# A change to a kernel

A Trainium2 kernel in raw Bass. Each change is traced through the code before it is run; then its result is given, and at the end why.

## The inputs

From the reference program:

~~~python
D_MODEL = 1024
BATCH = 1
SEQ = 1024
DEPTH = 1
CTX_LEN = 256
GRID_W = 64
D_MIX = D_MODEL
W_A = D_MIX // 4
W_B = D_MIX // 4
W_C = D_MIX // 4
W_D = D_MIX - W_A - W_B - W_C
MLSTM_HEADS = 4
MLSTM_HD = W_A // MLSTM_HEADS
MLSTM_CHUNK = 64
SGU_GROUPS = 4
SGU_GD = W_B // SGU_GROUPS
SGU_CHUNK = 128
CONV_WIDTH = 31
CONV_PAD = CONV_WIDTH // 2
S5_P = 16
S5_GROUPS = W_D // S5_P
S5_N = 64
D_FF = -(-8 * D_MODEL // (3 * 256)) * 256
ALPHA = (2 * DEPTH) ** 0.25
BETA = (8 * DEPTH) ** -0.25
LN_EPS = 1e-5
OFF_B = 4 * W_A + 4 * MLSTM_HEADS
OFF_C = OFF_B + 2 * W_B
OFF_D = OFF_C + 2 * W_C
P_IN = OFF_D + W_D
_first_inputs = first_inputs
_narrow_inputs = first_inputs
EPS = 1e-6
CONV_WIDTH_2 = 4
MIX_WIDTH = 2 * D_MODEL
ATT_HEAD_DIM = 64
ATT_WIDTH = MIX_WIDTH // 4
ATT_HEADS = ATT_WIDTH // ATT_HEAD_DIM
Q_BLOCK = 128
SSD_HEAD_DIM = 64
SSD_WIDTH = MIX_WIDTH // 2
SSD_HEADS = SSD_WIDTH // SSD_HEAD_DIM
SSD_GROUPS = 2
SSD_STATE = 128
SSD_CHUNK = 128
DT_MIN = 0.001
def setup_inputs(seed=0):
    out = dict(first_inputs(seed))
    for name, value in second_inputs(seed + 1).items():
        if name != "x":
            out[name + "_2"] = value
    return out
def setup_inputs(seed=0):
    import zlib
    import numpy as np
    out = dict(_drawn_inputs(seed))
    spreads = {}
    factors = {'s5_glu_b': 8.0,
     'norm_g_2': 6.458,
     'q_norm_g_2': 8.0,
     'k_norm_g_2': 8.0,
     'forget_b_2': 8.0,
     'ssd_conv_b_2': 64.0,
     'ssd_dt_bias_2': 2.919,
     'ssd_d_2': 200.0,
     'ssd_norm_g_2': 47.361,
     'lru_conv_b_2': 8.0,
     'lru_w_a_2': 6.585,
     'lru_b_a_2': 200.0,
     'lru_w_x_2': 3.319,
     'lru_b_x_2': 64.0}
    for name, (base, spread) in spreads.items():
        noise = np.random.default_rng([zlib.crc32(name.encode()), seed]).standard_normal(out[name].shape)
        drawn = base * np.exp(spread * noise) if base else spread * noise
        out[name] = jnp.asarray(drawn.astype(out[name].dtype))
    for name, factor in factors.items():
        out[name] = (out[name] * factor).astype(out[name].dtype)
    return out
~~~

## The kernel

This version passes the check below. Parts that the changes do not touch are left out, as marked.

~~~python
import math
from contextlib import ExitStack, contextmanager
import concourse.bass as bass
from concourse import mybir
P = 128
F32 = mybir.dt.float32
ALU = mybir.AluOpType
ACT = mybir.ActivationFunctionType
AX = mybir.AxisListType.X
PSB = 512
D = 1024
KT = D // P
T = 1024
NT = T // P
HALF = 512
# ... lines 16 to 34 left out
EPS = 1e-6
ATT_W, ATT_H, ATT_HD = 512, 8, 64
SSD_W, SSD_H, SSD_P, SSD_G, SSD_N, SSD_C = 1024, 16, 64, 2, 128, 128
# ... lines 38 to 60 left out
    def view(self, at, *shape, parts=P):
        n = math.prod(shape)
        assert at + n <= self.size, (at, shape)
        if at < X0:
            assert at + n <= X0
            v = self.t[0:parts, at:at + n]
        else:
            v = self.work[0:parts, at - X0:at - X0 + n]
        if len(shape) == 2:
            v = v.rearrange("p (a b) -> p a b", b=shape[1])
        elif len(shape) == 3:
            v = v.rearrange("p (a b c) -> p a b c", b=shape[1], c=shape[2])
        return v
# ... lines 74 to 94 left out
M_WX = M_SC2 + 8
M_SMALL = M_WX + 32
# ... lines 97 to 160 left out
def rounded(nc, S, name, at, *shape):
    return nc.alloc_sbuf_tensor_at(name, [P, *shape], FR, offset=S.base + 4 * at)
def psum(nc, ctx, name, *shape):
    return ctx.enter_context(nc.psum_tensor(name, [P, *shape], F32))
def col(S, name, i=0, n=1, parts=slice(0, P)):
    at, _ = COL[name]
# ... lines 167 to 169 left out
def stage_constants(nc, I, S):
    with memory(S) as ctx:
        s = semaphores(nc, S, ctx, "c", "memset masks rows x0 x1 cin turned x_out h_out cols silu dve")
        m = semaphores(nc, S, ctx, "ca", "w0 w1 w2 w3 w4 w5 w6 w7 done rowc rowd turned zero pick")
        A = S.arena
# ... lines 175 to 198 left out
        with block_of(nc, S) as block:
# ... lines 200 to 218 left out
            def _(act):
                n = 0
                for p, pack in enumerate(PACKS):
                    at = 0
                    for name, k in pack:
# ... lines 224 to 228 left out
                        else:
                            flat = {1: "a -> a", 2: "a b -> (a b)", 3: "a b c -> (a b c)"}[len(a.shape)]
# ... lines 231 to 237 left out
                for j in range(3):
                    part = slice(32 * j, 32 * j + 2)
                    nc.scalar.activation(pick[part, :], S.ident[part, part], ACT.Copy).then_inc(m.pick, 1)
# ... lines 241 to 257 left out
            def _(pool):
                pool.memset(S.ident, 0.0).then_inc(s.memset, 1)
                for t in (S.ones, S.t_le, S.t_ge, S.t_lt, S.t_gt):
                    pool.memset(t, 1.0).then_inc(s.memset, 1)
                pool.memset(S.mean, 1.0 / D).then_inc(s.memset, 1)
# ... lines 263 to 270 left out
            def _(pe):
# ... lines 272 to 300 left out
                for p, pack in enumerate(PACKS):
                    k = sum(n for _, n in pack)
                    pe.transpose(ps[:, p, 0:k], rows[0:k, p, :], S.ident[0:k, 0:k]).then_inc(s.turned, 1)
# ... lines 304 to 320 left out
            def _(dve):
# ... lines 322 to 349 left out
                nc.vector.tensor_tensor(S.mod[:, 0:n, :], pt[:, 0:2 * n].rearrange("p (a b) -> p a b", b=2),
                                        S.cols[:, at:at + n].unsqueeze(2).broadcast_to([P, n, 2]), ALU.add).then_inc(s.dve, 1)
# ... lines 352 to 373 left out
def stage_mlstm(nc, I, S):
    A = S.arena
# ... lines 376 to 382 left out
    W = A.view(z, 4, 4 * P)
# ... lines 384 to 402 left out
    with memory(S) as ctx:
        s = semaphores(nc, S, ctx, "ml", "kt ktc vs st stc rows dd m0 m1 scores w ahead states intra inter scaled sum dve"
# ... lines 405 to 408 left out
        with block_of(nc, S) as block:
            @block.tensor
            def _(pe):
# ... lines 412 to 421 left out
                def out(i):
                    if i == 0:
                        pe.wait_ge(s.states, NT - 1)
                        pe.wait_ge(s.ahead, NT - 1)
                        pe.wait_ge(s.stc, NT + 1)
                    else:
                        pe.wait_ge(s.scaled, i)
                    for a in range(2):
                        for e in range(2):
                            mm = pe.matmul(pE[:, e, a * 2 * V1:(a + 1) * 2 * V1], S.z[part[e], a, i * P:(i + 1) * P],
                                           CS[part[e], i, a, :, :].rearrange("p d v -> p (d v)"), start=True, stop=True)
                    mm.then_inc(s.inter, 1)
                    if i:
                        pe.wait_ge(s.sum, i)
                    for d in range(2):
                        pe.wait_ge(s.w, 2 * i + d + 1)
                        for h in range(HEADS):
                            a, e = h // 2, h % 2
                            mm = pe.matmul(pI[:, e, (2 * a + d) * V1:(2 * a + d + 1) * V1],
                                           W[:, 2 * (i % 2) + d, (2 * e + a) * P:(2 * e + a + 1) * P],
                                           S.vt[:, i * HEADS + h, :], start=True, stop=True)
                    mm.then_inc(s.intra, 1)
# ... lines 444 to 467 left out
                mm.then_inc(s.st, 1)
                pe.wait_ge(s.ktc, 4)
                for i in range(NT):
# ... lines 471 to 479 left out
                    mm.then_inc(s.st, 1)
# ... lines 481 to 497 left out
            def _(pool):
                for n, i in enumerate(order):
                    if n >= 2:
                        pool.wait_ge(s.st, n - 1)
# ... lines 502 to 514 left out
            def _(act):
                def state(i):
                    act.wait_ge(s.st, i + 2)
                    nc.scalar.activation(PS[:, i, :, :, :].rearrange("p a d v -> p (a d v)"),
                                         pE[:, (i + 1) % 2, 0:4 * V1], ACT.Copy).then_inc(s.stc, 1)
                act.wait_ge(s.st, 1)
# ... lines 521 to 544 left out
                def root(r):
                    act.wait_ge(s.var, r + 1)
                    nc.scalar.activation(rs[:, r, :], rs[:, r, :], ACT.Sqrt).then_inc(s.root, 1)
# ... lines 548 to 554 left out
            def _(dve):
# ... lines 556 to 606 left out
                def norm(r):
                    dve.wait_ge(s.root, r + 1)
                    step(nc.vector.reciprocal(rs[:, r, :], rs[:, r, :]))
                    nc.vector.tensor_tensor(heads(r), heads(r), rs[:, r, :].unsqueeze(2).broadcast_to([P, 8, HD]), ALU.mult)\
                        .then_inc(s.normed, 1)
# ... lines 612 to 657 left out
def s5_views(S):
    A = S.arena
    V = Views()
    DT = 2 * KT
    NS = S5CC + S5C
    V.N_CA = 2 * DT * 9 * S5P
    V.CA0 = X0
    V.ca = [A.view(X0 + i * DT * 9 * S5P, DT, 9 * S5P) for i in range(2)]
    z = KC0 + DT * 9 * S5P
    V.pw = [A.view(z + i * DT * 9, 9, DT) for i in range(2)]
    z += 2 * DT * 9
    V.bb = [A.view(z + i * DT * S5P, DT, S5P) for i in range(2)]
    z += 2 * DT * S5P
    V.p = [A.view(z + i * DT, DT) for i in range(9)] + [A.view(WR0 + 10368 + i * DT, DT) for i in range(15)]
    assert z + 9 * DT <= SV0
    V.wv = [A.view(Z0 + i * 2048, DT, S5L * S5P) for i in range(2)]
    V.T = [A.view(SV0, S5G, P), A.view(X0 + V.N_CA, S5G, P)]
    V.Kb = A.view(U50, S5G, P)
    V.K = A.view(U5C0, S5G, P)
    V.wvT = [A.view(SV0 + i * 2048, DT, P) for i in range(2)]
    V.tab = [A.view(X0 + i * DT * NS, DT, NS) for i in range(2)]
    V.UT = A.view(X0 + 2 * DT * NS, S5G, S5C + 2 * S5CC)
    V.Uj = A.view(U50, 2, S5L * (S5C + 2 * S5CC)).rearrange("p m (j c) -> p m j c", j=S5L)
    V.st = [A.view(SV0 + i * DT * NS, DT, NS) for i in range(2)]
    V.ca_back = Z0 + 6 * T
    V.w_back = WR0 + 4 * T
    V.wv0 = A.view(V.w_back + 2176, 2, KT * P)
    V.Km = A.view(V.w_back + 2176 + 2048, S5G, P)
    V.yc = A.view(V.w_back + 2176, S5L, W_MIX)
    V.ys = A.view(V.w_back, 2, T)
    return V
def stage_front(nc, I, S):
    V = s5_views(S)
    A = S.arena
    DT, NS = 2 * KT, S5CC + S5C
# ... lines 693 to 726 left out
    at = SV0
# ... lines 728 to 745 left out
    st, mv, var = A.view(z, NT, 6), A.view(z + 48, NT, 2), A.view(z + 64, NT)
# ... lines 747 to 763 left out
    with memory(S) as ctx:
        s = semaphores(nc, S, ctx, "fr", "w0 w1 w2 w3 wt wd wk ws rows done free kept u ut h_d h_a wv0")
# ... lines 766 to 779 left out
        with block_of(nc, S) as block:
            @block.sync
            def _(sp):
# ... lines 783 to 795 left out
                sp.dma_start(S.kept[0], A.view(X0, TILE8)).then_inc(s.kept, 16)
# ... lines 797 to 835 left out
            def _(pe):
# ... lines 837 to 975 left out
                pe.transpose(pt[:, 64:64 + S5G], drow.rearrange("g j p -> g (j p)"),
                             S.ident[0:S5G, 0:S5G]).then_inc(p.turned, 1)
# ... lines 978 to 1014 left out
            def _(act):
# ... lines 1016 to 1038 left out
                for n, (_, _, rows, cols, kind, i) in enumerate(jobs):
# ... lines 1040 to 1064 left out
                    if n == 12:
                        for h in range(2):
                            act.wait_ge(c.root, h + 1)
                            nc.scalar.activation(rs[:, cut[h]], rs[:, cut[h]], ACT.Sqrt).then_inc(c.inverse, 1)
                    if n == 14:
                        act.wait_ge(g.root, 1)
                        nc.scalar.activation(var, var, ACT.Sqrt).then_inc(g.root, 1)
# ... lines 1072 to 1094 left out
            def _(dve):
# ... lines 1096 to 1124 left out
                def input_output_weights():
# ... lines 1126 to 1145 left out
                    dve.wait_ge(s.kept, 16)
# ... lines 1147 to 1384 left out
def stage_s5(nc, I, S):
    V = s5_views(S)
    A = S.arena
    DT = 2 * KT
    NS = S5CC + S5C
# ... lines 1390 to 1397 left out
    st = A.view(SV0, 2, DT, NS)
# ... lines 1399 to 1410 left out
    with memory(S) as ctx:
# ... lines 1412 to 1417 left out
        with block_of(nc, S) as block:
# ... lines 1419 to 1521 left out
            def _(act):
                act.wait_ge(m.zero, 3)
                for j in range(3):
                    part = slice(32 * j, 32 * j + 2)
                    nc.scalar.activation(pick[part, :], S.ident[part, part], ACT.Copy).then_inc(m.pick, 1)
# ... lines 1527 to 1555 left out
            def _(dve):
                done = 0
                for n in range(0, DT, 2):
                    way = slice(None) if n < KT else slice(None, None, -1)
                    tre = [tr[:, n + i, :][:, way].unsqueeze(1).broadcast_to([P, 2, NS]) for i in range(2)]
                    tim = [ti[:, n + i, :][:, way].unsqueeze(1).broadcast_to([P, 2, NS]) for i in range(2)]
# ... lines 1562 to 1581 left out
                    for i in range(2):
                        dve.wait_ge(s.dve, done + 2 + i + 1)
                        nc.vector.tensor_tensor(w[i], g[i], tim[i], ALU.mult)
                        nc.vector.tensor_tensor(st[:, :, n + i, :], g[i], tre[i], ALU.mult).then_inc(s.dve, 1)
                    for i in range(2):
                        dve.wait_ge(s.dve, done + 4 + i + 1)
                        nc.vector.tensor_tensor(st[:, 0, n + i, :], st[:, 0, n + i, :], w[i][:, 1, :], ALU.add)
                        c = nc.vector.tensor_tensor(st[:, 1, n + i, :], st[:, 1, n + i, :], w[i][:, 0, :], ALU.subtract)
# ... lines 1590 to 1611 left out
                chain(nc.vector.tensor_tensor(S.mod[:, a:a + n, :], pt[:, 0:2 * n].rearrange("p (a b) -> p a b", b=2),
                                              S.cols[:, at + a:at + a + n].unsqueeze(2).broadcast_to([P, n, 2]), ALU.add))
# ... lines 1614 to 1623 left out
XC0 = C0
ZS0 = XC0 + 12 * T
XT0 = ZS0 + NT * SSD_W
BT0 = XT0 + NT * SSD_W
YY0 = BT0 + NT * SSD_G * SSD_N
SM0 = XC0 + 22 * T + 6 * KT * P * 11 // 8 + 4 * HALF + 400
assert YY0 + 2048 <= SM0 and SM0 + 944 <= SIZE
# ... lines 1631 to 1636 left out
def stage_back(nc, I, S):
    here = lambda name, at, *shape: nc.alloc_sbuf_tensor_at(name, [P, *shape], F32, offset=S.base + 4 * at)
    h_part = S.first_half
    at = X0 + TILE8
    hid_part = rounded(nc, S, "hid_part", at, 2, FT, HALF)
    x_old = here("x_old", at, KT, T)
    y1_part = rounded(nc, S, "y1_part", at + TILE8, 2, KT, HALF)
    x_new = here("x_new", XC0 + 8 * T, KT, HALF)
    at += 2 * FT * HALF
    assert at == XC0 + 22 * T
    w_part = rounded(nc, S, "w_part", at, 2, 2, KH, P)
# ... lines 1648 to 1659 left out
    kept_in = S.kept[0].rearrange("p (k t) -> p k t", t=T)
    kept = S.kept[1].rearrange("p (k t) -> p k t", t=T)
# ... lines 1662 to 1681 left out
    with ExitStack() as ctx:
# ... lines 1683 to 1687 left out
        po, pn = others[:, 0:2, :], others[:, 2:4, :]
        next_part = SsdProjection(nc, I, S, ctx, pi, others, [w_raw[:, i].rearrange("p k c -> p (k c)") for i in range(2)],
                                  s.lo, s.used, s.hid_lo, sent)
        with nc.Block() as block:
            @block.sync
            def _(sp):
# ... lines 1694 to 1698 left out
                next_part.sync(sp)
            @block.gpsimd
            def _(pool):
# ... lines 1702 to 1705 left out
                for half in range(2):
                    for g in range(2):
                        pool.wait_ge(s.final, KT * half + 4 * g + 4)
                        pool.dma_start(kept[:, 4 * g:4 * g + 4, cut[half]],
                                       x_new[:, 4 * g:4 * g + 4, :] if half else r[:, 4 * g:4 * g + 4, cut[0]])\
# ... lines 1711 to 1716 stand in the diff
                    pe.wait_ge(s.lo, n + 1)
                    for k in range(kt):
                        if k == 4 and middle:
# ... lines 1720 to 1739 left out
                for half in range(2):
                    for m in range(WO):
# ... lines 1742 to 1753 left out
                        three(po[:, m % 2, :], n, KT, lambda b, k: y_part[half][:, b, k, :], True, True, middle)
                        if n == 10:
                            variance(0, range(3, 6))
                for half in range(2):
# ... lines 1758 to 1772 left out
                    for m in range(KT):
                        o = 2 * WO + KT * half + m
                        pe.wait_ge(s.out, o - 1)
                        for j in range(2):
# ... lines 1777 to 1779 left out
                            three(po[:, m % 2, :], first_of(half) + IN + 2 * m + j, KH,
# ... lines 1781 to 1783 left out
                next_part.first_half(pe, 0)
                variance(4, range(KT))
                next_part.first_half(pe, 1)
                next_part.first_half(pe, 2)
                variance(5, range(KT), 0)
                next_part.first_half(pe, 3)
                next_part.tensor(pe, s.rest)
            @block.scalar
            def _(act):
# ... lines 1793 to 1822 left out
                def root(g):
                    act.wait_ge(s.root, g + 1)
                    nc.scalar.activation(rs, rs, ACT.Sqrt).then_inc(s.sqrt, 1)
# ... lines 1826 to 1916 left out
            def _(dve):
# ... lines 1918 to 1953 left out
                def root(g, bank=1, eps=LN_EPS):
                    dve.wait_ge(s.var, VAR_MM[g + 1])
                    nc.vector.tensor_scalar(rs, pn[:, bank, :], 1.0 / D, eps, ALU.mult, ALU.add).then_inc(s.root, 1)
# ... lines 1957 to 1990 left out
                def out(half, m):
                    dve.wait_ge(s.x, KT * half + m + 1)
                    dve.wait_ge(s.used, first_of(half) + IN + 2 * m + 2)
                    nc.vector.scalar_tensor_tensor(out=r[:, m, cut[half]], in0=po[:, m % 2, :],
                                                   scalar=S.mod[:, m + 40, 0:1], in1=r[:, m, cut[half]],
                                                   op0=ALU.mult, op1=ALU.add).then_inc(s.out, 1)
# ... lines 1997 to 2025 left out
                for half in range(2):
                    base = first_of(half)
                    for p in range(FT + 1):
# ... lines 2029 to 2062 left out
                        if half and p == 18:
                            root(3, 0, EPS)
# ... lines 2065 to 2080 left out
                    if half:
                        next_part.lo(dve, 0)
# ... lines 2083 to 2086 left out
                next_part.zero(dve)
                next_part.lo(dve, 1)
                center(3, 1, range(4, KT))
                next_part.lo(dve, 2)
# ... lines 2091 to 2093 left out
                next_part.lo(dve, 3)
                root(5, 0, EPS)
# ... lines 2096 to 2101 left out
                next_part.vector(dve)
# ... lines 2103 to 2109 left out
class Pieces:
    def __init__(self, nc, S, name, at, slots, cap):
        self.cap, self.slots = cap, slots
        self.raw = [S.arena.view(at + i * cap, cap) for i in range(2)]
        self.part = rounded(nc, S, f"{name}_part", at + 2 * cap, slots, 2, cap)
# ... lines 2115 to 2124 left out
def ssd_small(S):
    A = S.arena
    V = Views()
    V.dtok, V.dt, V.adt, V.et, V.e, V.ln, V.ww = (A.view(SM0 + 128 * i, NT, SSD_H) for i in range(7))
    V.dtb, V.alog, V.dsk = (A.view(SM0 + 896 + 16 * i, SSD_H) for i in range(3))
    V.ea, V.ds = (A.view(M_SMALL + 128 * i, NT, SSD_H) for i in range(2))
    return V
class SsdProjection:
    QN, N_SC, N, CAP = 256, 12, 20, 1088
    def __init__(self, nc, I, S, ctx, ps, pt, raw, raw_taken, slot_taken, small_free, stored):
        self.nc, self.I, self.S, self.ps, self.pt, self.raw = nc, I, S, ps, pt, raw
        self.raw_taken, self.slot_taken, self.small_free, self.stored = raw_taken, slot_taken, small_free, stored
        A = S.arena
        self.w = I["w_in_2"].rearrange("l (k p) n -> p (l k) n", p=P)
        self.V = ssd_small(S)
        self.xc = A.view(XC0, 12, T)
        self.pads = [A.view(ZS0 + j * (T + 4), T + 4) for j in range(4)]
        self.zs = A.view(ZS0, NT, SSD_W)
        self.xt = A.view(XT0, NT, SSD_W)
        self.bt = A.view(BT0, NT, SSD_G * SSD_N)
# ... lines 2145 to 2150 stand in the diff
                                              " turned fa fd")
    def width(self, n):
        return self.QN + SSD_H if n in (12, 13) else self.QN
# ... lines 2154 to 2179 left out
    def sync(self, sp):
        s, w, V = self.s, self.w, self.V
        for n in range(self.N):
# ... lines 2183 to 2189 left out
            else:
# ... lines 2191 to 2195 left out
                if self.width(n) > self.QN:
                    sp.dma_start(dst[:, :, self.QN:], w[:, rows, DT_OFF:DT_OFF + SSD_H]).then_inc(landed, 16)
            if n == 4:
                sp.wait_ge(self.small_free, 2 * FT)
                for dst, name in ((V.dtb, "ssd_dt_bias_2"), (V.alog, "ssd_a_log_2"), (V.dsk, "ssd_d_2")):
                    sp.dma_start(dst, self.I[name].broadcast_to([P, SSD_H])).then_inc(s.in_, 16)
    def tile(self, pe, n, h, ready=None):
        s, S, u = self.s, self.S, self.unit(n, h)
# ... lines 2204 to 2216 left out
    def tensor(self, pe, ready):
        s, S, ps, pt = self.s, self.S, self.ps, self.pt
# ... lines 2219 to 2223 left out
        for x in range(4):
# ... lines 2225 to 2235 left out
            if x == 1:
                pe.wait_ge(s.adt, 1)
                for n, m in enumerate((S.t_le, S.t_gt, S.ones)):
                    mm = pe.matmul(pt[:, 0, n * P:(n + 1) * P], m, self.V.adt.rearrange("p c h -> p (c h)"),
# ... lines 2240 to 2243 left out
        for n, (m, h) in enumerate(self.jobs):
            if n >= 4:
                pe.wait_ge((s.fd, s.fa)[n % 2], (n - 4) // 2 + 1)
            for i in range(4):
                t = pe.transpose(pt[:, n % 4, i * P:(i + 1) * P], self.xc[:, m, (4 * h + i) * P:(4 * h + i + 1) * P],
                                 S.ident)
# ... lines 2250 to 2252 left out
    def place(self, m, h):
        return self.xt[:, 4 * h:4 * h + 4, m * P:(m + 1) * P] if m < 8 else \
            self.bt[:, 4 * h:4 * h + 4, (m - 8) * P:(m - 7) * P]
# ... lines 2256 to 2264 left out
    def scalar(self, act):
        nc, s, V = self.nc, self.s, self.V
# ... lines 2267 to 2280 left out
        for x, q in enumerate(self.quarters):
            n = self.N_SC + 2 * x
            for i in range(NT):
                u = 2 * self.N_SC + NT * x + i
                act.wait_ge(s.done, u + 1)
                if x == 0:
                    nc.scalar.activation(V.dtok[:, i, :], self.ps[:, u % 4, self.QN:self.QN + SSD_H], ACT.Copy)
# ... lines 2288 to 2299 left out
            if x == 2:
                act.wait_ge(s.sums, 1)
                for n, dst in enumerate((V.ea, V.ds, V.et)):
                    nc.scalar.activation(dst, self.pt[:, 0, n * P:(n + 1) * P].rearrange("p (c h) -> p c h", h=SSD_H),
                                         ACT.Exp).then_inc(s.ea, 1)
        for n, (m, h) in enumerate(self.jobs):
# ... lines 2306 to 2311 stand in the diff
    def vector(self, dve):
        nc, S, s, V = self.nc, self.S, self.s, self.V
        taps = lambda m, k: col(S, "ssd_conv_w_2", 12 * k + m)
# ... lines 2315 to 2331 left out
        step(nc.vector.tensor_tensor(V.dt, V.dtok, V.dtb.unsqueeze(1).broadcast_to([P, NT, SSD_H]), ALU.add))
        step(nc.vector.tensor_scalar(V.ww, V.dt, -1.0, None, ALU.mult))
        nc.vector.tensor_tensor(V.e, V.ww, V.dt, ALU.min).then_inc(s.act, 1)
# ... lines 2335 to 2337 left out
        log1p_tail(step, nc, V.e, V.ln, V.ww, V.ww)
        step(nc.vector.tensor_scalar(V.dt, V.dt, 0.0, None, ALU.max))
        step(nc.vector.tensor_tensor(V.dt, V.dt, V.ww, ALU.add))
        step(nc.vector.tensor_scalar(V.alog, V.alog, -1.0, None, ALU.mult))
        nc.vector.tensor_tensor(V.adt, V.dt, V.alog.unsqueeze(1).broadcast_to([P, NT, SSD_H]), ALU.mult)\
            .then_inc(s.adt, 1)
# ... lines 2344 to 2349 stand in the diff
                nc.vector.tensor_copy(self.place(m, h), self.ps_of(n)).then_inc(s.fd, 1)
def stage_lru(nc, I, S):
    A = S.arena
    w = I["w_in_2"].rearrange("l (k p) n -> p (l k) n", p=P)
    xc, r, g, m2 = (A.view(Z0 + i * 4 * T, 4, T) for i in range(4))
    W = Pieces(nc, S, "lj", Z0 + 16 * T, 4, T)
    bd = A.view(W.end, 8, P)
    e, ln, ww, cl = (A.view(W.end + T + i * 4, 4) for i in range(4))
# ... lines 2358 to 2362 left out
    with memory(S) as ctx:
# ... lines 2364 to 2368 left out
        with block_of(nc, S) as block:
# ... lines 2370 to 2413 left out
            def _(act):
# ... lines 2415 to 2457 left out
                for m in range(4):
                    act.wait_ge(s.sq, m + 1)
                    nc.scalar.activation(m2[:, m, :], m2[:, m, :], ACT.Sqrt).then_inc(s.root, 1)
# ... lines 2461 to 2464 left out
            def _(dve):
# ... lines 2466 to 2471 left out
                step(nc.vector.tensor_scalar(ww, lam, -1.0, None, ALU.mult))
                nc.vector.tensor_tensor(e, ww, lam, ALU.min).then_inc(s.act, 1)
# ... lines 2474 to 2479 left out
                log1p_tail(step, nc, e, ln, ww, ww)
                step(nc.vector.tensor_scalar(cl, lam, -1.0, 0.0, ALU.mult, ALU.max))
                step(nc.vector.tensor_tensor(cl, cl, ww, ALU.add))
# ... lines 2483 to 2515 left out
def stage_project_att(nc, I, S):
    A = S.arena
# ... lines 2518 to 2520 left out
    W = Pieces(nc, S, "aj", VB0 + 6 * T, 4, 4 * FW)
# ... lines 2522 to 2527 left out
    f, e, ln, ww = fw
# ... lines 2529 to 2538 left out
    with memory(S) as ctx:
        s = semaphores(nc, S, ctx, "aj", "r0 r1 hi lo done free bias act exped dve logs rows one squared mean eps root")
# ... lines 2541 to 2544 left out
        with block_of(nc, S) as block:
# ... lines 2546 to 2563 left out
            def _(pe):
                def mean(m):
                    pe.wait_ge(s.squared, m + 1)
                    if m:
                        pe.wait_ge(s.eps, m)
                    for h in range(2):
                        mm = pe.matmul(pm[:, h, :], S.blk, sq[:, h * HALF:(h + 1) * HALF], start=True, stop=True)
                    mm.then_inc(s.mean, 1)
# ... lines 2572 to 2604 left out
            def _(act):
# ... lines 2606 to 2610 left out
                def root(m):
                    act.wait_ge(s.eps, m + 1)
                    nc.scalar.activation(rs[:, m % 2, :], rs[:, m % 2, :], ACT.Sqrt).then_inc(s.root, 1)
# ... lines 2614 to 2632 left out
                for m in range(12):
# ... lines 2634 to 2644 left out
                    if m < 8:
                        act.wait_ge(s.free, U0 + 2 * m + 2)
                        if m:
                            act.wait_ge(s.mean, m)
# ... lines 2649 to 2652 left out
            def _(dve):
# ... lines 2654 to 2666 left out
                nc.vector.tensor_tensor(e, ww, f, ALU.min).then_inc(s.act, 1)
# ... lines 2668 to 2670 left out
                nc.vector.tensor_tensor(ww, ww, f, ALU.subtract).then_inc(s.logs, 1)
                step(nc.vector.memset(one, 1.0))
                step(nc.vector.tensor_scalar(gq, col(S, "q_norm_g_2"), ATT_HD ** -0.5, None, ALU.mult))
                def divide(m):
                    dve.wait_ge(s.mean, m + 1)
                    nc.vector.tensor_scalar(rs[:, m % 2, :], pm[:, :, :].rearrange("p a b -> p (a b)"), EPS, None, ALU.add)\
                        .then_inc(s.eps, 1)
# ... lines 2678 to 2691 left out
def stage_attention(nc, I, S):
    A = S.arena
# ... lines 2694 to 2707 left out
    at = C0 + T
# ... lines 2709 to 2720 left out
    W = S.w_fo = Pieces(nc, S, "fo", FX0, 2, 2 * T)
# ... lines 2722 to 2751 left out
    with memory(S) as ctx:
        s = semaphores(nc, S, ctx, "at", "set ct ctc q_d q_a consts scores late early logits m hi x turned mr soft exped pv num sums to"
# ... lines 2754 to 2757 left out
        po = psum(nc, ctx, "at_o", 2, PSB)
# ... lines 2759 to 2768 left out
        with block_of(nc, S) as block:
# ... lines 2770 to 2789 left out
            def _(pe):
# ... lines 2791 to 2809 left out
                pe.wait_ge(s.consts, 2)
# ... lines 2811 to 2853 left out
            def _(act):
# ... lines 2855 to 2860 left out
                def numerators(n):
# ... lines 2862 to 2864 left out
                    for e in range(2):
                        nc.scalar.activation(num[part[e], n % 2, :], po[part[e], e, :], ACT.Copy).then_inc(s.num, 1)
# ... lines 2867 to 2895 left out
                for e in range(2):
                    nc.scalar.activation(inv[part[e], (H - 1) % 2, :], po[part[1 - e], e, :], ACT.Copy).then_inc(s.num, 1)
# ... lines 2898 to 2917 left out
            def _(dve):
# ... lines 2919 to 2923 left out
                nc.vector.tensor_scalar(late, S.t_ge, -1.0, 1e30, ALU.add, ALU.mult)
                nc.vector.tensor_scalar(early, S.t_le, -1.0, 1e30, ALU.add, ALU.mult)
                for e in range(2):
                    nc.vector.tensor_tensor(pick_r[rows[e], :], S.ident[rows[e], 64 * e:64 * e + 8],
                                            S.ident[rows[e], 64 * e + 32:64 * e + 40], ALU.add)
                step(nc.vector.memset(X, 0.0))
                step(nc.vector.memset(mx, -3.0e38))
                for e in range(2):
                    nc.vector.tensor_tensor(c_r[64 * e + 32:64 * e + 40, :], S.crow, c_r[0:8, :].bitcast(F32),
                                            ALU.subtract).then_inc(s.consts, 1)
                nc.vector.tensor_copy(qk_r[1][:, :], qk[:, 1, :]).then_inc(s.q_d, 1)
                def sums(n):
# ... lines 2936 to 2938 left out
                    for e in range(2):
                        row = slice(64 - 64 * e, 65 - 64 * e)
                        nc.vector.tensor_copy(sm[row, n % 2, :], po[row, e, :]).then_inc(s.sums, 1)
# ... lines 2942 to 2997 left out
def stage_ssd(nc, I, S):
    A = S.arena
    NC, HG = T // SSD_C, SSD_H // SSD_G
    zs = A.view(ZS0, NT, SSD_W)
    xt = A.view(XT0, NT, SSD_W)
    bt = A.view(BT0, NT, SSD_G * SSD_N)
    xc = A.view(XC0, 12, T)
    V = ssd_small(S)
    dt, adt, ea, ds, et, dsk = V.dt, V.adt, V.ea, V.ds, V.et, V.dsk
    at = XC0
    R = A.view(at, SSD_H, P)
    E = [A.view(at + 2048 * (1 + i), SSD_H, P) for i in range(2)]
    xds = A.view(at + 6144, SSD_W)
# ... lines 3011 to 3020 stand in the diff
    flat = lambda v: v.rearrange("p a b -> p (a b)")
    gn, _ = COL["ssd_norm_g_2"]
    with memory(S) as ctx:
        s = semaphores(nc, S, ctx, "ss", "consts sent R skip xdt xds G seg E M offs decayed added Y summed y_ok kept st_mm"
                                      " upd sq ms root inv diag turned outa outd")
# ... lines 3026 to 3028 left out
        po = psum(nc, ctx, "ss_o", 2, PSB)
        with block_of(nc, S) as block:
            @block.sync
            def _(sp):
                for c in range(NC):
                    sp.wait_ge(s.outa, 4 * c + 4)
                    sp.wait_ge(s.outd, c + 1)
                    sp.dma_start(S.kept_mix[0][:, c * SSD_W:(c + 1) * SSD_W], zs[:, c, :]).then_inc(s.sent, 16)
                sp.wait_ge(s.sent, 16 * NC)
# ... lines 3038 to 3057 stand in the diff
                    tok = slice(c * P, (c + 1) * P)
                    if c:
                        pe.wait_ge(s.M, 2 * c)
                    for g in range(SSD_G):
# ... lines 3062 to 3068 stand in the diff
                            pe.wait_ge(s.E, u - 2)
                        pe.matmul(pa[:, u % 3, :], S.t_gt, R[:, 4 * q:4 * q + 4, :].rearrange("p h l -> p (h l)"),
                                  start=True, stop=False)
                        pe.matmul(pa[:, u % 3, :].rearrange("p (h l) -> p h l", l=P), ident_r[:, :],
                                  early_r[:, :].unsqueeze(1).broadcast_to([P, 4, P]), start=False, stop=True)\
                            .then_inc(s.seg, 1)
                def turn(c):
                    pe.wait_ge(s.diag, 2 * c + 2)
                    for k in range(8):
# ... lines 3078 to 3089 stand in the diff
                            mm = pe.matmul(po[:, g, :], xc[:, 10 + g, tok], st[:, g * HALF:(g + 1) * HALF],
                                           start=True, stop=True)
                        mm.then_inc(s.offs, 1)
                    pe.wait_ge(s.xdt, c + 1)
                    if c >= 2:
                        pe.wait_ge(s.outa, 4 * c - 4)
                        pe.wait_ge(s.outd, c - 1)
                    for h in range(SSD_H):
                        if h % HG == 0:
                            pe.wait_ge(s.M, 2 * c + h // HG + 1)
# ... lines 3100 to 3112 stand in the diff
                pe.wait_ge(s.outa, 4 * NC - 4)
                pe.wait_ge(s.outd, NC - 1)
                turn(NC - 1)
            @block.scalar
            def _(act):
                def decays(c):
                    for q in range(4):
                        u = 4 * c + q
                        act.wait_ge(s.seg, u + 1)
                        if c >= 2:
                            act.wait_ge(s.Y, c - 1)
                        nc.scalar.activation(E[c % 2][:, 4 * q:4 * q + 4, :],
                                             pa[:, u % 3, :].rearrange("p (h l) -> p h l", l=P), ACT.Exp)\
                            .then_inc(s.E, 1)
                def out(c):
                    act.wait_ge(s.turned, c + 1)
# ... lines 3129 to 3152 stand in the diff
                        dve.wait_ge(s.E, 4 * c + 2 * g + 2)
                        e = E[c % 2][:, g * HG:(g + 1) * HG, :]
                        nc.vector.tensor_tensor(e, e, pg[:, g * P:(g + 1) * P].unsqueeze(1).broadcast_to([P, HG, P]),
                                                ALU.mult).then_inc(s.M, 1)
                def norm(c):
                    dve.wait_ge(s.root, c + 1)
                    nc.vector.reciprocal(ms[:, c, :], ms[:, c, :]).then_inc(s.inv, 1)
                    dve.wait_ge(s.inv, c + 1)
# ... lines 3161 to 3167 stand in the diff
                    nc.vector.tensor_tensor(zs[:, c, HALF:].rearrange("p (k t) -> p k t", t=P),
                                            pd[:, 1, :].rearrange("p (k t) -> p k t", t=P),
                                            S.cols[:, gn + 4:gn + 8].unsqueeze(2).broadcast_to([P, 4, P]), ALU.mult)\
# ... lines 3171 to 3208 stand in the diff
def stage_out(nc, I, S):
    A = S.arena
    w = I["w_out_2"].rearrange("l (k p) n -> p (l k) n", p=P)
    HI = [rounded(nc, S, f"fo_hi{i}", Z0 + 4 * i * T, 4, T) for i in range(4)]
    LO = [rounded(nc, S, f"fo_lo{i}", H0 + 4 * i * T, 4, T) for i in range(4)]
    W = S.w_fo
# ... lines 3215 to 3218 left out
    kept = S.kept[1].rearrange("p (k t) -> p k t", t=T)
# ... lines 3220 to 3231 left out
    with memory(S) as ctx:
# ... lines 3233 to 3236 left out
        with block_of(nc, S) as block:
            @block.sync
            def _(sp):
# ... lines 3240 to 3244 left out
                for n in range(KT):
# ... lines 3246 to 3248 left out
                    sp.dma_start(x2[n % 2], kept[:, n, :]).then_inc(xs[n % 2], 16)
# ... lines 3250 to 3258 left out
            def _(pe):
                def turn(n):
# ... lines 3261 to 3263 left out
                    for i in range(NT):
                        t = pe.transpose(pt[:, 2 * (n % 2) + i // 4, (i % 4) * P:(i % 4 + 1) * P], r[:, i * P:(i + 1) * P],
                                         S.ident)
# ... lines 3267 to 3333 left out
    A = S.arena
    S.xT = A.view(X0, KT, T)
    S.ctxT = A.view(C0, KT, TC)
    S.z = A.view(Z0, Z_TILES, T)
    S.kct = A.view(KC0, NTC, W_MIX)
    S.vt = A.view(VT0, (NT + NTC) * HEADS, HD + 1)
    S.gates = A.view(GT0, NT + NTC, 16)
    S.sv = A.view(SV0, NT, W_MIX)
    S.htok = A.view(Z0 + 10 * T, NT * HEADS, HD).rearrange("p (i h) d -> p i h d", h=HEADS)
    S.crow = A.view(C0, T)[0:ATT_H, :]
def build(nc, I, out, upto=99, dumps=()):
    used_semaphores[0] = 0
    with ExitStack() as ctx:
        S = Views()
        S.group = None
        S.base = -(-nc.sbuf_base // 32) * 32
        arena = ctx.enter_context(nc.sbuf_tensor("arena", [P, X0], F32))
        A = S.arena = Arena(arena, SIZE)
        S.ident, S.ones, S.mean, S.t_le, S.t_ge, S.t_lt, S.t_gt, S.blk = (
            A.view(m, P) for m in (M_IDENT, M_ONES, M_MEAN, M_TLE, M_TGE, M_TLT, M_TGT, M_BLK))
        S.cols = A.view(M_COLS, N_COLS)
        S.mod = A.view(M_MOD, 48, 2)
        S.cs = A.view(M_CS, KT, 2)
        S.sc1 = A.view(M_SC1, KT, 2)
        S.sc2 = A.view(M_SC2, KT)
        S.x_w, S.x_b, S.h_w, S.h_b = (A.view(M_WX + 8 * i, KT) for i in range(4))
        S.hT = A.view(H0, KT, T)
        S.yT = S.hT
        S.a = A.view(M_SMALL, NT + NTC, 8)
        S.expn = A.view(M_SMALL + 80, NT, 8)
        S.u = A.view(M_SMALL + 144, NT + NTC, 8)
        S.w_in = A.view(M_SMALL + 224, NT, 8).rearrange("p i (e a d) -> p i e a d", e=2, a=2)
        S.floor = A.view(M_SMALL + 288, NT, 8).rearrange("p i (e a d) -> p i e a d", e=2, a=2)
        S.decay = A.view(M_SMALL + 352, NT, 4)
        S.M = [A.view(H0 + d * T, T)[0:8, :] for d in range(2)]
        S.out = out
        S.kept = [nc.dram_tensor(f"kept_{i}", (P, TILE8), F32, kind="Internal").ap() for i in range(2)]
        S.spill = nc.dram_tensor("spilled", (P, 10752), F32, kind="Internal").ap()
        S.kept_u = nc.dram_tensor("kept_u", (P, 2, S5L, S5C + 2 * S5CC), F32, kind="Internal").ap()
        S.sums = [nc.dram_tensor(f"sums_{i}", (2 * ATT_H, 2, HALF), F32, kind="Internal").ap() for i in range(2)]
        S.kept_mix = [nc.dram_tensor(f"kept_mix_{i}", (P, k * T), F32, kind="Internal").ap() for i, k in enumerate((8, 4))]
        S.first_half = rounded(nc, S, "h_part", X0, 2, KT, HALF)
        S.second_half = rounded(nc, S, "h2_part", H0, KT, T)
        S.h2 = lambda part, k, at, n: S.first_half[:, part, k, at:at + n] if at < HALF else \
# ... lines 3378 to 3410 left out
~~~

## The check

Each version is built for the chip and then run in the instruction-level simulator with its race detector on. The run must end, and the outputs must be finite and agree with the reference within bounds. A version can fail by a data race, a semaphore race, a deadlock, NaN or inf, wrong values, a read of memory that it has not written, or a refusal by the build. The simulator fills memory that was never written with NaN and refuses most reads of bytes that still belong to an earlier tile.

## Change 1, to the kernel above

~~~diff
--- before.py
+++ after.py
@@ -1711,6 +1711,7 @@
                             .then_inc(sent[g], 16)
                 for g in range(2):
                     pool.wait_ge(sent[g], 32)
+                next_part.gpsimd(pool)
             @block.tensor
             def _(pe):
                 def three(bank, n, kt, moving, first, last, middle=None):
@@ -2145,6 +2146,9 @@
         w0, size = XC0 + 22 * T, KH * P
         places = (w0 + 640, w0 + 2 * size, ZS0 + 8 * T, w0 + 6 * size, ZS0 + 4 * (T + 4))
         self.parts = [rounded(nc, S, f"sj_part{i}", at, 2, self.CAP) for i, at in enumerate(places)]
+        S.ss_ident = rounded(nc, S, "ss_ident", YY0 + 2048, P)
+        S.ss_early = rounded(nc, S, "ss_early", YY0 + 2048 + 128, P)
+        self.R = A.view(XC0, SSD_H, P)
         self.quarters = [3, 0, 1, 2]
         self.jobs = [(m, h) for m in range(10) for h in range(2)]
         self.s = semaphores(nc, S, ctx, "sj", "r0 r1 hi lo done free taps conv zero silu in_ act exped dve adt sums ea"
@@ -2306,6 +2310,12 @@
             if n % 2:
                 act.wait_ge(s.turned, n + 1)
                 nc.scalar.activation(self.place(m, h), self.ps_of(n), ACT.Copy).then_inc(s.fa, 1)
+    def gpsimd(self, pool):
+        s, S, V = self.s, self.S, self.V
+        pool.wait_ge(s.adt, 1)
+        pool.wait_ge(s.turned, 4)
+        pool.tensor_tensor(self.R, S.t_le.unsqueeze(1).broadcast_to([P, SSD_H, P]),
+                           V.adt[:, 0, :].unsqueeze(2).broadcast_to([P, SSD_H, P]), ALU.mult)
     def zero(self, dve):
         for j in range(4):
             self.nc.vector.memset(self.pads[j][:, 0:4], 0.0).then_inc(self.s.zero, 1)
@@ -2344,6 +2354,8 @@
         for n in (18, 19):
             self.lo(dve, n)
         dve.wait_ge(s.done, 2 * self.N_SC + 4 * NT)
+        nc.vector.tensor_copy(S.ss_ident[:, :], S.ident)
+        nc.vector.tensor_scalar(S.ss_early[:, :], S.t_le, -1.0, 1e30, ALU.add, ALU.mult)
         for n, (m, h) in enumerate(self.jobs):
             if n % 2 == 0:
                 dve.wait_ge(s.turned, n + 1)
@@ -3011,10 +3023,10 @@
     st = A.view(at + 7168, SSD_W)
     yy = [A.view(YY0 + i * 1024, SSD_W) for i in range(2)]
     at = YY0 + 2048
-    ident_r = rounded(nc, S, "ss_ident", at, P)
-    early_r = rounded(nc, S, "ss_early", at + 128, P)
+    ident_r, early_r = S.ss_ident, S.ss_early
     diag = A.view(at + 256, 2, P)
     ms = A.view(M_SMALL + 256, NC, 2)
+    eps = A.view(M_SMALL + 272, 2)
     assert at + 512 <= SM0
     bh = lambda v: v.unsqueeze(2).broadcast_to([P, SSD_H, SSD_P])
     hd = lambda v: v.rearrange("p (h d) -> p h d", d=SSD_P)
@@ -3038,20 +3050,20 @@
             @block.gpsimd
             def _(pool):
                 for c in range(NC):
-                    if c:
-                        pool.wait_ge(s.seg, 4 * c)
-                    pool.tensor_tensor(R, S.t_le.unsqueeze(1).broadcast_to([P, SSD_H, P]),
-                                       adt[:, c, :].unsqueeze(2).broadcast_to([P, SSD_H, P]), ALU.mult)\
-                        .then_inc(s.R, 1)
                     if c >= 2:
                         pool.wait_ge(s.sq, 2 * c - 2)
                     pool.tensor_tensor(hd(yy[c % 2]), hd(xt[:, c, :]), bh(dsk), ALU.mult).then_inc(s.skip, 1)
                     pool.wait_ge(s.skip, c + 1)
                     pool.tensor_tensor(hd(xt[:, c, :]), hd(xt[:, c, :]), bh(dt[:, c, :]), ALU.mult).then_inc(s.xdt, 1)
-                    pool.wait_ge(s.xdt, c + 1)
-                    if c:
-                        pool.wait_ge(s.st_mm, c)
-                    pool.tensor_tensor(hd(xds), hd(xt[:, c, :]), bh(ds[:, c, :]), ALU.mult).then_inc(s.xds, 1)
+                    if c + 1 < NC:
+                        pool.wait_ge(s.seg, 4 * c + 4)
+                        pool.tensor_tensor(R, S.t_le.unsqueeze(1).broadcast_to([P, SSD_H, P]),
+                                           adt[:, c + 1, :].unsqueeze(2).broadcast_to([P, SSD_H, P]), ALU.mult)\
+                            .then_inc(s.R, 1)
+                        pool.wait_ge(s.xdt, c + 1)
+                        if c:
+                            pool.wait_ge(s.st_mm, c)
+                        pool.tensor_tensor(hd(xds), hd(xt[:, c, :]), bh(ds[:, c, :]), ALU.mult).then_inc(s.xds, 1)
             @block.tensor
             def _(pe):
                 def decays(c):
@@ -3062,7 +3074,8 @@
                         mm = pe.matmul(pg[:, g * P:(g + 1) * P], xc[:, 8 + g, tok], xc[:, 10 + g, tok],
                                        start=True, stop=True)
                     mm.then_inc(s.G, 1)
-                    pe.wait_ge(s.R, c + 1)
+                    if c:
+                        pe.wait_ge(s.R, c)
                     for q in range(4):
                         u = 4 * c + q
                         if u >= 3:
@@ -3078,12 +3091,9 @@
                         t = pe.matmul(pd[:, k // 4, (k % 4) * P:(k % 4 + 1) * P], zs[:, c, k * P:(k + 1) * P],
                                       diag[:, k // 4, :], start=True, stop=True)
                     t.then_inc(s.turned, 1)
-                pe.wait_ge(s.consts, 2)
                 decays(0)
                 for c in range(NC):
                     tok = slice(c * P, (c + 1) * P)
-                    if c + 1 < NC:
-                        decays(c + 1)
                     if c:
                         pe.wait_ge(s.upd, c)
                         for g in range(SSD_G):
@@ -3100,13 +3110,18 @@
                         o = pd[:, h // HG, (h % HG) * SSD_P:(h % HG + 1) * SSD_P]
                         mm = pe.matmul(o, E[c % 2][:, h, :], xt[:, c, h * SSD_P:(h + 1) * SSD_P], start=True, stop=True)
                     mm.then_inc(s.Y, 1)
-                    pe.wait_ge(s.xds, c + 1)
-                    if c:
-                        pe.wait_ge(s.added, c)
-                    for g in range(SSD_G):
-                        mm = pe.matmul(po[:, g, :], bt[:, c, g * P:(g + 1) * P], xds[:, g * HALF:(g + 1) * HALF],
-                                       start=True, stop=True)
-                    mm.then_inc(s.st_mm, 1)
+                    if c == 0:
+                        decays(1)
+                    if c + 1 < NC:
+                        pe.wait_ge(s.xds, c + 1)
+                        if c:
+                            pe.wait_ge(s.added, c)
+                        for g in range(SSD_G):
+                            mm = pe.matmul(po[:, g, :], bt[:, c, g * P:(g + 1) * P], xds[:, g * HALF:(g + 1) * HALF],
+                                           start=True, stop=True)
+                        mm.then_inc(s.st_mm, 1)
+                    if c + 2 < NC:
+                        decays(c + 2)
                     if c:
                         pe.wait_ge(s.y_ok, c + 1)
                         turn(c - 1)
@@ -3129,24 +3144,26 @@
                     for k in range(4):
                         nc.scalar.activation(zs[:, c, k * P:(k + 1) * P], pd[:, 0, k * P:(k + 1) * P], ACT.Copy,
                                              scale=S.cols[:, gn + k:gn + k + 1]).then_inc(s.outa, 1)
+                def root(c):
+                    act.wait_ge(s.ms, c + 1)
+                    nc.scalar.activation(ms[:, c, :], ms[:, c, :], ACT.Sqrt).then_inc(s.root, 1)
                 decays(0)
+                decays(1)
                 for c in range(NC):
-                    if c >= 2:
-                        out(c - 2)
-                    if c + 1 < NC:
-                        decays(c + 1)
+                    if c + 2 < NC:
+                        decays(c + 2)
                     for g in range(2):
                         act.wait_ge(s.y_ok, c + 1)
                         nc.scalar.activation(yy[c % 2][:, g * HALF:(g + 1) * HALF], zs[:, c, g * HALF:(g + 1) * HALF],
                                              ACT.Square, accum_out=ms[:, c, g:g + 1]).then_inc(s.sq, 1)
-                    act.wait_ge(s.ms, c + 1)
-                    nc.scalar.activation(ms[:, c, :], ms[:, c, :], ACT.Sqrt).then_inc(s.root, 1)
+                    if 0 < c < NC - 1:
+                        out(c - 1)
+                    root(c)
                 out(NC - 2)
                 out(NC - 1)
             @block.vector
             def _(dve):
-                nc.vector.tensor_copy(ident_r[:, :], S.ident).then_inc(s.consts, 1)
-                nc.vector.tensor_scalar(early_r[:, :], S.t_le, -1.0, 1e30, ALU.add, ALU.mult).then_inc(s.consts, 1)
+                nc.vector.memset(eps, EPS).then_inc(s.consts, 1)
                 def products(c):
                     dve.wait_ge(s.G, c + 1)
                     for g in range(SSD_G):
@@ -3161,7 +3178,7 @@
                     if c:
                         dve.wait_ge(s.turned, c)
                     for g in range(2):
-                        nc.vector.tensor_scalar(diag[:, g, :], S.ident, ms[:, c, g:g + 1], None, ALU.mult)\
+                        nc.vector.tensor_tensor(diag[:, g, :], S.ident, ms[:, c, g:g + 1].broadcast_to([P, P]), ALU.mult)\
                             .then_inc(s.diag, 1)
                 def out(c):
                     dve.wait_ge(s.turned, c + 1)
@@ -3171,38 +3188,45 @@
                         .then_inc(s.outd, 1)
                 def mean(c):
                     dve.wait_ge(s.sq, 2 * c + 2)
-                    nc.vector.tensor_scalar(ms[:, c, :], ms[:, c, :], 1.0 / HALF, EPS, ALU.mult, ALU.add).then_inc(s.ms, 1)
+                    if c == 0:
+                        dve.wait_ge(s.consts, 1)
+                    nc.vector.scalar_tensor_tensor(out=ms[:, c, :], in0=ms[:, c, :], scalar=1.0 / HALF, in1=eps,
+                                                   op0=ALU.mult, op1=ALU.add).then_inc(s.ms, 1)
                 products(0)
                 for c in range(NC):
                     y = yy[c % 2]
+                    if 0 < c < NC - 1:
+                        products(c + 1)
                     if c >= 2:
                         out(c - 2)
-                    if c + 1 < NC:
-                        products(c + 1)
+                    if c:
+                        mean(c - 1)
                     dve.wait_ge(s.skip, c + 1)
                     if c:
-                        norm(c - 1)
                         dve.wait_ge(s.offs, c)
                         nc.vector.tensor_tensor(hd(flat(po[:, :, :])), hd(flat(po[:, :, :])), bh(ea[:, c, :]), ALU.mult)\
                             .then_inc(s.decayed, 1)
                         dve.wait_ge(s.decayed, c)
                         nc.vector.tensor_tensor(y, y, flat(po[:, :, :]), ALU.add).then_inc(s.added, 1)
-                        nc.vector.tensor_tensor(hd(st), hd(st), bh(et[:, c, :]), ALU.mult).then_inc(s.kept, 1)
+                        if c + 1 < NC:
+                            nc.vector.tensor_tensor(hd(st), hd(st), bh(et[:, c, :]), ALU.mult).then_inc(s.kept, 1)
+                        norm(c - 1)
                         dve.wait_ge(s.added, c)
-                    else:
-                        nc.vector.memset(V.ww[:, 0, 0:1], 0.0).then_inc(s.kept, 1)
                     dve.wait_ge(s.Y, c + 1)
                     nc.vector.tensor_tensor(flat(pd[:, :, :]), flat(pd[:, :, :]), y, ALU.add).then_inc(s.summed, 1)
                     dve.wait_ge(s.summed, c + 1)
                     nc.vector.tensor_tensor(zs[:, c, :], flat(pd[:, :, :]), zs[:, c, :], ALU.mult).then_inc(s.y_ok, 1)
-                    dve.wait_ge(s.st_mm, c + 1)
-                    if c:
-                        dve.wait_ge(s.kept, c + 1)
-                        k = nc.vector.tensor_tensor(st, st, flat(po[:, :, :]), ALU.add)
-                    else:
-                        k = nc.vector.tensor_copy(st, flat(po[:, :, :]))
-                    k.then_inc(s.upd, 1)
-                    mean(c)
+                    if c == 0:
+                        products(1)
+                    if c + 1 < NC:
+                        dve.wait_ge(s.st_mm, c + 1)
+                        if c:
+                            dve.wait_ge(s.kept, c)
+                            k = nc.vector.tensor_tensor(st, st, flat(po[:, :, :]), ALU.add)
+                        else:
+                            k = nc.vector.tensor_copy(st, flat(po[:, :, :]))
+                        k.then_inc(s.upd, 1)
+                mean(NC - 1)
                 norm(NC - 1)
                 out(NC - 2)
                 out(NC - 1)
~~~

### Trace

**Step 1. Hunks in order.**
- `stage_back` Pool: calls `next_part.gpsimd(pool)` after its `sent` waits.
- `SsdProjection.__init__`: `S.ss_ident` and `S.ss_early` at YY0+2048 and YY0+2176; `self.R` at XC0, 2048 floats.
- New `gpsimd`: waits `adt` 1 and `turned` 4, then writes R for chunk 0, no increment.
- `vector`: DVE writes both constants after the `done` wait.
- `stage_ssd` views: reuse of the constants; `eps` at M_SMALL+272, 2 floats.
- Pool: R for c+1 written after `xdt`; xds dropped at c=7.
- PE: `R` wait becomes c; `consts` wait removed; decays two ahead; state matmul dropped at c=7.
- ACT: decays two ahead, `out(c-1)` and `root(c)` at the end of a trip.
- DVE: eps memset; diag by `tensor_tensor`; mean by `scalar_tensor_tensor`; order of products, mean, norm changed; `kept` no longer incremented at c=0.

**Step 2. Does R overwrite live xc?** R covers XC0 to XC0+2T, that is xc[:,0:2,:]. The jobs are (0,0),(0,1),(1,0),(1,1) first, and each transposes four blocks of `self.xc[:, m, (4*h+i)*P...]`. Job n is announced as `turned` n+1 (the readers wait exactly that), so 4 means both rows have been read. The later xc readers are jobs m≥2 and, in the next stage, rows 8 to 11. `pool.wait_ge(s.turned, 4)` settles it. The operand `V.adt[:, 0, :]` is covered by `wait_ge(s.adt, 1)`. GpSimd touches only SBUF here.

**Step 3. Do the constants hit a live buffer?** With size = KH*P = 1408 (SM0's term 6*KT*P*11//8 = 8448 matches six of them), w0+6*size = XC0+30976. `parts[3]` spans 2176 floats, to XC0+33152. The constants occupy XC0+32768 to 33024, inside it. Their writes follow `dve.wait_ge(s.done, 2*N_SC + 4*NT)` = 56. Units run to 24+8*3+7 = 55, announced as 56, so every weight matmul has finished; TensorE matmuls complete in program order. The writers of that slot precede its matmuls. xt, bt and yy end at XC0+32768, and SM0 is XC0+33424. Neither transposed output nor small tables reach the constants.

**Step 4. Crossing the block.** R, ss_ident and ss_early are read in `stage_ssd` with no wait: the removed waits are `consts` 2 and `R` 1. All three are written inside the previous block. The last bt copies there also have no waiter inside their block and are read by the next stage, so the crossing rests on the block's end. The new Pool write is the same kind of crossing, though it carries no increment; no printed line shows it failing.

**Step 5. eps.** ms takes M_SMALL+256 to 272 (NC*2 = 16); eps 272 to 274; ea and ds end at 256. The memset increments `consts`, and `mean(0)` waits `consts` 1 before reading. All operands of the scalar_tensor_tensor start at partition 0. The diag operand is `ms[:, c, g:g+1].broadcast_to([P, P])`, a legal zero-step read, after `wait_ge(s.inv, c+1)`. The values equal the former multiply and add.

**Step 6. Semaphore counts.** R: Pool trips 0..6 give 1..7; decays(7) waits 7. Each R rewrite waits `seg` 4c+4, the end of decays(c), so PE is not still reading. kept: trips 1..6 give 1..6, and trip c waits c. st_mm, xds and upd end at 7; the highest waits are 7 for xds (c=6), 7 for st_mm (DVE c=6) and 7 for upd (PE c=7).

**Step 7. First trips.** PE decays(0) gives seg 4; ACT E 4; DVE products(0) M 2; Pool xdt 1; PE Y 1. Pool then writes R(1) and xds(0). PE decays(1): M≥2, R≥1. ACT decays(1) gives E 8. DVE: y_ok 1, products(1) with M 4, then st_mm 1, upd 1. PE: st_mm(0), then decays(2) with M≥4 and R≥2; Pool's R(2) needs seg 8, already passed. ACT decays(2), squares(0), root(0) waiting ms 1. DVE trip 1: products(2) needs G 3 and E 12, issued before root(0), then mean(0). Does norm(0) block? It waits root 1, which mean(0) has enabled. No cycle.

**Step 8. Middle trip c=3.** ACT decays(5) waits Y 4. PE Y(3) waits outa 8 and outd 2: ACT out(1) ran in trip 2, and DVE out(1) runs early in trip 3. PE turn(1) ran in PE trip 2, needing diag 4 from norm(1) in DVE trip 2. PE decays(5) needs M 10 from products(4), at the start of DVE trip 3, and R 5 from Pool trip 4. Pool trip 4 waits sq 6, squares(2), done in ACT trip 2, and seg 20, decays(4), done in PE trip 2. ACT squares(3), out(2), root(3) follow; root waits mean(3) in DVE trip 4, whose products(5) needs only the E increments ACT gave before.

**Step 9. Last trips.** PE c=6 has no further decays and runs turn(5). At c=7: upd 7, offs, outa 24 from out(5) in ACT trip 6, Y 8, turn(6) on diag 14. ACT trip 7 squares, then root(7) waits ms 8 from `mean(NC - 1)`. DVE norm(7) waits turned 7, then gives diag 16, then out(6) gives outd 7. ACT out(6) gives outa 28. PE passes both waits and turns 7. Everything ends.

**Step 10. Reuse hazards.**
- E: ACT decays(c) waits Y c-1, the previous reader of that half.
- pg: G waits M 2c. pa: `E` u-2 keeps the three banks apart.
- pd: Y(1) follows upd 1, which DVE issues after the y_ok(0) read in its FIFO, and M 4 likewise; later trips wait outa and outd; turn(c-1) waits y_ok c+1.
- po: the state matmul waits `added` c; offs waits `upd` c.
- yy: Pool's c≥2 write waits sq 2c-2, after the DVE sum and ACT square of c-2.
- diag: norm(c) waits turned c. st: kept follows `offs` c.
- xds: waits st_mm c. Each has a closing line.

**Step 11. Weighing.** Dropping the state update at c=7 loses nothing, since no later chunk reads st. The riskiest new access is Pool's early R write over xc, closed by `pool.wait_ge(s.turned, 4)`; the remaining risk is its unsignalled crossing of the block end. No fault follows from the printed lines, and the forecast is a pass.

Verdict before the run: it passes the check (chance of passing: 86 in 100).

### Result

The version passed the check. It also gave the right result on a Trainium2 chip.

## Why change 1 passed

A near version failed with a data race:

~~~text
RaceCondition: Single-core race (core 0)
WRITE(ss_ident_3651) without proper synchronization with prior op WRITE(sj_part3_3649) which is DVE instruction #1288, but this WRITE is only synchronized with DVE instructions through #1285.
Prior Instruction I-11693 : DVE TensorTensor wait:S[sj_hi]>=20 out=[dt.float32r@sj_part3_3649_set+1088:[[2176, 128], [1, 1024]]] in=[dt.float32@w_raw_3625_set+1408:[[2816, 128], [1, 1024]], dt.float32@sj_part3_3649_set:[[2176, 128], [1, 1024]]] op=AluOpType.subtract  update:S[sj_lo]++1
Current Instruction I-11694 : DVE TensorCopy out=[dt.float32r@ss_ident_3651_set:[[128, 128], [1, 128]]] in=[dt.float32@arena_set:[[10240, 128], [1, 128]]] 
~~~

From that version to this one:

~~~diff
--- before.py
+++ after.py
@@ -2354,7 +2354,7 @@
         for n in (18, 19):
             self.lo(dve, n)
+        dve.wait_ge(s.done, 2 * self.N_SC + 4 * NT)
         nc.vector.tensor_copy(S.ss_ident[:, :], S.ident)
         nc.vector.tensor_scalar(S.ss_early[:, :], S.t_le, -1.0, 1e30, ALU.add, ALU.mult)
-        dve.wait_ge(s.done, 2 * self.N_SC + 4 * NT)
         for n, (m, h) in enumerate(self.jobs):
             if n % 2 == 0:
~~~

The easiest place to break was the new pair of constants. `S.ss_ident` sits at `YY0 + 2048`, which is XC0+32768, and the fourth slot in `places` starts at `w0 + 6 * size`, XC0+30976, and spans 2176 floats. Its second half, from XC0+32064, is the low part of a weight piece, and the constants lie inside it.

The near version issued the copy directly after `self.lo(dve, n)`. Its message names exactly that pair: the DVE `subtract` into `sj_part3` at +1088, followed by the `TensorCopy` into `ss_ident`, synchronised only through DVE instruction #1285 when #1288 was needed. The two versions differ only in the place of `dve.wait_ge(s.done, 2 * self.N_SC + 4 * NT)`.

Here that wait comes first. It asks for 24 + 32 = 56, the last projection unit, so the matmuls that read the slot have completed, and they could only run after the low part was written. The same wait therefore orders both the old DVE write and the PE reads before the constants.

The rule comes from the message: program order on DVE does not order two writes of the same bytes, while a semaphore chain does. The near version on a chip: not run.

The trace in hindsight. Step 3 decided it: it placed the constants inside `parts[3]` and closed the overlap with the `done` wait at 56. Its "The writers of that slot precede its matmuls" rests on left-out lines of `tensor`; the message shows the write it concerns.

Step 8 is false in "needs only the E increments": `products(5)` also waits `dve.wait_ge(s.G, c + 1)`, G at 6, which PE gives in `decays(5)` of its trip 3. The schedule still runs.

Step 4 rests on the end of the block. The pass settles, for this simulator and this chip run, that R and both constants reach `stage_ssd` safely without the removed waits.

To carry over. When a constant is moved early into bytes that overlap a staging slot, check that a semaphore wait covering the slot's last write and last read stands before the first new write, even if the old and new writers share the Vector queue.
